# A change to a kernel

A Trainium2 kernel in raw Bass. Each change is traced through the code before it is run; then its result is given, and at the end why.

## The inputs

From the reference program:

~~~python
D_MODEL = 1024
BATCH = 1
SEQ = 1024
DEPTH = 1
GRID_W = 64
CTX_LEN = 256
RWKV_WIDTH = 512
RWKV_HEAD = 64
RWKV_HEADS = RWKV_WIDTH // RWKV_HEAD
DECAY_LORA = 32
AAA_LORA = 32
GATE_LORA = 96
DIFF_WIDTH = D_MODEL - RWKV_WIDTH
DIFF_HEAD = 64
DIFF_HEADS = DIFF_WIDTH // (2 * DIFF_HEAD)
D_FF = 2816
CONV_W = 3
Q_BLOCK = 128
ROPE_THETA = 10000.0
NORM_EPS = 1e-6
LN_X_EPS = 64e-5
SUBLN_EPS = 1e-5
ATTN_SCALE = DIFF_HEAD ** -0.5
RWKV_SPLITS = (RWKV_WIDTH, 2 * RWKV_WIDTH, 3 * RWKV_WIDTH,
               3 * RWKV_WIDTH + DECAY_LORA, 3 * RWKV_WIDTH + DECAY_LORA + AAA_LORA)
RWKV_COLS = 3 * RWKV_WIDTH + DECAY_LORA + AAA_LORA + GATE_LORA
DIFF_QK = DIFF_HEADS * 2 * DIFF_HEAD
DIFF_V = DIFF_HEADS * 2 * DIFF_HEAD
IN_COLS = RWKV_COLS + 2 * DIFF_QK + DIFF_V
DEPTH_2 = 2
N_META = 16
N_MIXERS = 2
N_CONV_LAYERS = (DEPTH_2 + 1) // 2
N_GLA_LAYERS = DEPTH_2 // 2
DN_ALPHA = (2 * DEPTH_2) ** 0.25
DN_BETA = (8 * DEPTH_2) ** -0.25
LN_EPS = 1e-5
RMS_EPS = 1e-6
def setup_inputs(seed=0):
    out = dict(first_inputs(seed))
    for name, value in second_inputs(seed + 1).items():
        if name != "x":
            out[name + "_2"] = value
    return out
def setup_inputs(seed=0):
    import zlib
    import numpy as np
    out = dict(_drawn_inputs(seed))
    spreads = {}
    factors = {'g_pre_mix': 2.872,
     'g_post_mix': 3.077,
     'g_pre_ffn': 2.941,
     'g_post_ffn': 3.453,
     'w2_fwd': 7.788,
     'a0_fwd': 8.0,
     'w2_bwd': 8.0,
     'a0_bwd': 8.0,
     'ln_x_w': 5.985,
     'ln_x_b': 8.0,
     'lam_k1': 3.397,
     'lam_q2': 8.0,
     'subln_w': 4.074,
     'ffn_conv_b': 4.678,
     'conv_b_in_2': 8.0,
     'conv_b_dw_2': 8.0,
     'conv_norm_g_2': 8.0,
     'conv_norm_b_2': 8.0,
     'conv_b_out_2': 3.739,
     'gla_b_a_2': 8.0,
     'gla_norm_g_2': 8.0}
    for name, (base, spread) in spreads.items():
        noise = np.random.default_rng([zlib.crc32(name.encode()), seed]).standard_normal(out[name].shape)
        drawn = base * np.exp(spread * noise) if base else spread * noise
        out[name] = jnp.asarray(drawn.astype(out[name].dtype))
    for name, factor in factors.items():
        out[name] = (out[name] * factor).astype(out[name].dtype)
    return out
~~~

## The kernel

This version passes the check below. Parts that the changes do not touch are left out, as marked.

~~~python
from contextlib import ExitStack
from concourse import mybir
F32 = mybir.dt.float32
I32 = mybir.dt.int32
ALU = mybir.AluOpType
ACT = mybir.ActivationFunctionType
AX = mybir.AxisListType
P = 128
BANK = 512
D = 1024
KD = D // P
SEQ, CTX, META = 1024, 256, 16
# ... lines 13 to 28 left out
SLOT = KD * 512
# ... lines 30 to 36 left out
    def then_inc(self, sem, by):
        return self
class Engine:
    def __init__(self, engine=None):
        self.e, self.covered = engine, {}
    def wait_ge(self, sem, value):
        if self.e is not None and self.covered.get(sem.name, 0) < value:
            self.covered[sem.name] = value
            self.e.wait_ge(sem, value)
    def dma_start(self, out, in_):
        return self.e.dma_start(out, in_) if self.e is not None else Unissued()
# ... lines 48 to 51 left out
    def activation(self, out, in_, func, scale=1.0, bias=0.0, accum=None):
        if self.e is None:
            return Unissued()
        kw = {} if accum is None else {"accum_out": accum}
        return self.e.activation(out, in_, func, bias=bias, scale=scale, **kw)
# ... lines 57 to 72 left out
    def reduce(self, out, a, op, negate=False):
        if self.e is None:
            return Unissued()
        return self.e.tensor_reduce(out, a, AX.X, op, negate=negate)
# ... lines 77 to 93 left out
class Signal:
# ... lines 95 to 97 left out
    def tick(self, *key):
        self.n += self.step
        if key:
            self.note(*key)
        return self.sem, self.step
# ... lines 103 to 105 left out
    def by(self, *key):
        return self.sem, self.at[key] if self.numbered else self.at.get(key, 0)
    def now(self):
        return self.sem, self.n
    def final(self):
        return self.sem, self.total
    def restart(self):
        self.total, self.n, self.numbered = self.n, 0, True
class Slots:
# ... lines 115 to 117 left out
    def restart(self):
        self.turn, self.held, self.taken = -1, [None] * len(self.views), set()
    def take(self, *key):
        self.turn = (self.turn + 1) % len(self.views)
        before, self.held[self.turn] = self.held[self.turn], key
        assert key not in self.taken, key
        self.taken.add(key)
        self.place[key] = self.turn
        return self.views[self.turn], self.ended.get(before, [])
    def view(self, *key):
        return self.views[self.place.get(key, 0)]
    def end(self, key, *signals):
        self.ended[key] = signals
# ... lines 131 to 137 left out
    def view(self, at, n, **shape):
        v = self.t[:, at:at + n]
        if shape:
            names = list(shape)
            v = v.rearrange("p (" + " ".join(names) + " rest) -> p " + " ".join(names) + " rest", **shape)
        return v
class Stage:
    def __init__(self, k, name):
        self.t, self.v, self.s, self.g = (k.new_signal(f"{name}_{e}_done") for e in ("tensor", "vector", "scalar", "pool"))
    def ends(self):
        return [x.final() for x in (self.t, self.v, self.s, self.g)]
# ... lines 149 to 151 left out
        self.nc, self.io, self.ctx = nc, io, ctx
        cols = 53200
        self.sb = Arena(ctx.enter_context(nc.sbuf_tensor("sbuf_all", [P, cols], F32)), cols)
# ... lines 155 to 158 left out
        self.bank = self.slots([self.ps[:, i * BANK:(i + 1) * BANK] for i in range(8)])
    def new_signal(self, name, by=1):
# ... lines 161 to 163 left out
    def dma(self, name):
        if name not in self.dmas:
            self.dmas[name] = self.new_signal(f"landed_{name}", 16)
        return self.dmas[name]
# ... lines 168 to 173 left out
def block_view(slot, n, k=KD):
    return slot[:, 0:k * n].rearrange("p (k n) -> p k n", n=n)
def load_block(K, sy, key, w, c0, n, k0=0, k=KD):
    slot, ended = K.weights.take(*key)
    for s in ended:
        sy.wait_ge(*s)
    got = K.dma(f"w{K.weights.place[key]}")
    src = w[k0 * P:(k0 + k) * P, c0:c0 + n].rearrange("(k p) n -> p k n", p=P)
    sy.dma_start(block_view(slot, n, k), src).then_inc(*got.tick(*key))
def open_block(K, eng, key, n, k=KD):
    eng.wait_ge(*K.dma(f"w{K.weights.place[key]}").by(*key))
    return block_view(K.weights.view(*key), n, k)
def open_bank(K, te, *key, ring=None):
    bank, ended = (ring or K.bank).take(*key)
# ... lines 188 to 214 left out
def opening_memory(K):
    sb, io = K.sb, K.io
    K.w_at = sb.at
    sb.take(3 * SLOT)
    K.weights = K.slots([sb.view(K.w_at + i * SLOT, SLOT) for i in range(3)])
    K.ident, K.ones = sb.take(P), sb.take(P)
    K.zero, K.spare = sb.view(42000, P), sb.view(42200, P * 7, m=7)
    K.staging = [sb.view(40000 + i * P, P) for i in range(7)]
    K.before_at = sb.at
    K.before, K.upto = sb.take(P), sb.take(P)
    K.later_at = sb.at
    K.later, K.from_ = sb.take(P), sb.take(P)
    K.level = {"upper": sb.take(P * 7, m=7), "lower": sb.take(P * 7, m=7)}
    K.heads = sb.take(P)
    K.groups = parameter_groups(io)
    total = sum(n for g in K.groups for _, _, n, _ in g)
    K.par = sb.take(total)
    K.col, K.par_at, K.group_at, at = {}, {}, [], 0
    for g in K.groups:
        K.group_at.append(at)
        for name, _, n, _ in g:
# ... lines 236 to 238 left out
    K.silu_c = sb.take(16).rearrange("p (k two) -> p k two", two=2)
    K.mod, K.modc = sb.take(48), sb.take(16)
    K.gs1, K.gs1c = sb.take(KD), sb.take(KD)
    K.hT_at = sb.at
    K.hT = sb.take(KD * ALL, k=KD)
    raw_at = 26200
    assert sb.at <= raw_at
    K.raw = sb.view(raw_at, 3 * 4 * D).rearrange("p (g i d) -> p g i d", g=3, i=4)
    K.raw_stat, K.raw_junk = sb.view(38500, 10), sb.view(38520, D)
# ... lines 248 to 253 stand in the diff
def opening_pool(K, ge):
    G = K.opening.g
    ge.memset(K.zero, 0.0).then_inc(*G.tick())
    ge.wait_ge(*G.now())
    ge.memset(K.ones, 1.0).then_inc(*G.tick())
    ge.wait_ge(*G.now())
    ge.select(K.ident, K.zero, [[-1, P]], 0, 1, ALU.not_equal, 1.0).then_inc(*G.tick("ident"))
    for out, step, mult, op in ((K.before, 1, -1, ALU.is_gt), (K.upto, 1, -1, ALU.is_ge), (K.later, -1, 1, ALU.is_gt),
# ... lines 262 to 283 left out
            ge.tt(out, out, order, ALU.mult).then_inc(*G.tick())
    ge.wait_ge(*G.now())
    ge.copy(K.heads, same[64]).then_inc(*G.tick())
def load_params(K, eng, g):
    n, got = 0, K.dma(f"params{g}")
    eng.wait_ge(*K.opening.v.by("cleared"))
    for _, ap, rows, width in K.groups[g]:
        eng.dma_start(K.staging[g][n:n + rows, 0:width], ap).then_inc(*got.tick())
        n += rows
# ... lines 293 to 323 stand in the diff
        for a, b, scale, shift in ((CTX, ALL, K.gs1, K.mod), (0, CTX, K.gs1c, K.modc)):
            x = K.hT[:, j, a:b]
            se.activation(x, x, ACT.Identity, scale=scale[:, j:j + 1], bias=shift[:, j:j + 1]).then_inc(*O.s.tick("first_norm", j, a))
def opening_vector(K, ve):
    O = K.opening
    V = O.v
    def params(g):
        n = K.group_at[g + 1] - K.group_at[g]
        ve.wait_ge(*O.t.by("params", g))
# ... lines 333 to 337 left out
    ve.wait_ge(*O.g.by("ident"))
    ve.reduce(K.pick, K.ident.rearrange("p (g n) -> p n g", n=32)[:, 0:2, :], ALU.add).then_inc(*V.tick("pick"))
    params(0)
    def scaled(g):
        n, s = K.row_groups[g][2], sum(x[2] for x in K.row_groups[:g])
        stat = K.raw_stat[:, s:s + n]
        ve.wait_ge(*O.s.by("squares", g))
        ve.wait_ge(*V.now())
        ve.ts(stat, stat, 1.0 / D, ALU.mult, 1e-6, ALU.add).then_inc(*V.tick("mean", g))
        ve.wait_ge(*O.s.by("root", g))
        ve.recip(stat, stat).then_inc(*V.tick())
        ve.wait_ge(*V.now())
        for i in range(n):
            row = K.raw[:, g, i, :]
            ve.ts(row, row, K.raw_stat[:, s + i:s + i + 1], ALU.mult).then_inc(*V.tick("rows", g))
    def modulation(block):
        row = K.mod_row[block % 2]
        ve.wait_ge(*O.t.by("mod", block))
        if block >= 2:
            ve.wait_ge(*O.t.by("mod_turned", block - 2))
        ve.copy(row, K.bank.view("mod", block)).then_inc(*V.tick("mod_row", block))
        K.bank.end(("mod", block), V.now())
    def mod_turned(block):
        cols = slice(4 * block, 4 * block + 4)
        b2 = K.bank.view("mod_turned", block)[:, 0:8].rearrange("p (j two) -> p j two", two=2)
        ve.wait_ge(*O.t.by("mod_turned", block))
        for to, n in ((K.mod, 0), (K.modc, 1)):
            ve.tt(to[:, cols], b2[:, :, n], K.col["b_mod"][:, cols], ALU.add).then_inc(*V.tick())
        K.bank.end(("mod_turned", block), V.now())
    def turned(g):
        _, _, n, col = K.row_groups[g]
        for j in range(0, KD, 2):
            key = ("rows", g, j)
            ve.wait_ge(*O.t.by(*key))
# ... lines 372 to 388 stand in the diff
    mod_turned(3)
    ve.wait_ge(*V.now())
    ve.stt(K.gs1, K.mod[:, 8:16], 1.0, K.col["g_pre_mix"], ALU.add, ALU.mult).then_inc(*V.tick())
    ve.stt(K.gs1c, K.modc[:, 8:16], 1.0, K.col["g_pre_mix"], ALU.add, ALU.mult).then_inc(*V.tick("mod_ready"))
    ve.wait_ge(*V.now())
    for j in range(0, KD, 2):
        for a, b, scale, shift in ((CTX, ALL, K.gs1, K.mod), (0, CTX, K.gs1c, K.modc)):
            x = K.hT[:, j, a:b]
            ve.ts(x, x, scale[:, j:j + 1], ALU.mult, shift[:, j:j + 1], ALU.add).then_inc(*V.tick("first_norm", j, a))
def opening_tensor(K, te):
    O = K.opening
    def params(g):
        n = K.group_at[g + 1] - K.group_at[g]
        te.wait_ge(*K.dma(f"params{g}").final())
        te.wait_ge(*O.g.by("ident"))
# ... lines 404 to 416 stand in the diff
        for j in range(4):
            done = te.matmul(bank[:, 2 * j:2 * j + 2], K.mod_row[block % 2][:, j * P:(j + 1) * P], K.pick)
        done.then_inc(*O.t.tick("mod_turned", block))
    def rows(g):
        n = K.row_groups[g][2]
        te.wait_ge(*O.v.by("rows", g))
        for j in range(KD):
            bank = open_bank(K, te, "rows", g, j)
            for i in range(n):
# ... lines 426 to 450 stand in the diff
    sb = K.sb
    K.yd_at = sb.at
    K.ydT = sb.take(4 * SEQ, h=4)
    K.q, K.k = sb.take(4 * SEQ, h=4), sb.take(4 * ALL, h=4)
    K.v = sb.take(10 * DIFF, i=10)
    at = sb.at
    K.cos, K.sin = sb.take(SEQ), sb.take(SEQ)
    K.rot = [sb.take(BANK), sb.take(BANK)]
    sb.at = at
    K.lam = sb.take(8)
    K.p0, K.p1 = [sb.take(ALL) for _ in range(3)], [sb.take(ALL) for _ in range(2)]
    K.pT = sb.take(ALL)
    K.stats = sb.take(4 * 16)
    K.ssq = sb.take(32)
    K.sq_junk = sb.take(P)
    K.o_rows = K.ydT.rearrange("p h (i e) -> p h i e", e=P)
    K.scores = [K.ps[:, 0:ALL], K.ps[:, ALL:2 * ALL]]
    K.turn_bank = {0: K.ps[:, 6 * BANK:7 * BANK], 4: K.ps[:, 7 * BANK:8 * BANK], 8: K.ps[:, 5 * BANK:5 * BANK + 256]}
    K.weigh_bank = K.ps[:, 5 * BANK + 256:5 * BANK + 384]
    K.score_done = K.new_signal("softmax_score_done")
    K.yd_dram = K.nc.dram_tensor("yd_spill", (P, 4, SEQ), F32).ap()
    sb.at = K.yd_at
# ... lines 473 to 476 left out
def heads_tensor(K, te):
    H, hT = K.heads_, K.hT
    te.wait_ge(*K.opening.g.final())
    def rows(k, a, b):
        te.wait_ge(*(K.opening.s if k % 2 else K.opening.v).by("first_norm", k, CTX))
        return hT[:, k, CTX + a:CTX + b]
    w = open_block(K, te, ("q",), 512)
# ... lines 484 to 488 left out
    K.weights.end(("q",), H.t.now())
    for e in (K.opening.v, K.opening.s):
        te.wait_ge(*e.final())
    w = open_block(K, te, ("k",), 512)
    for j in range(4):
        for s, (a, b) in enumerate(SPANS):
            bank = open_bank(K, te, "k", j, s)
            product(te, bank[:, 0:b - a], lambda k: w[:, k, j * P:(j + 1) * P], lambda k: hT[:, k, a:b],
                    KD).then_inc(*H.t.tick("k", j, s))
    K.weights.end(("k",), H.t.now())
    w = open_block(K, te, ("v",), 512)
    for i in range(10):
        bank = open_bank(K, te, "v", i)
        product(te, bank, lambda k: hT[:, k, i * P:(i + 1) * P], lambda k: w[:, k, :], KD).then_inc(*H.t.tick("v", i))
    K.weights.end(("v",), H.t.now())
def heads_scalar(K, se):
    H = K.heads_
# ... lines 506 to 509 left out
    def turned(n):
        for half in range(2):
            x, rot, _ = rope_views(K, n, half)
            if n >= 4:
                se.wait_ge(*H.v.by("k", n - 4))
            se.wait_ge(*H.s.by("qk", n))
            if n:
                se.wait_ge(*H.v.by("rope", n - 1, half))
            for at in range(0, P, 64):
                se.activation(rot[at:at + 32, :], x[at + 32:at + 64, :], ACT.Copy, scale=-1.0).then_inc(*H.s.tick())
                se.activation(rot[at + 32:at + 64, :], x[at:at + 32, :], ACT.Copy).then_inc(*H.s.tick("rope", n, half))
    for j in range(4):
        for s in range(2):
            se.wait_ge(*H.t.by("q", j, s))
            se.activation(K.q[:, j, s * 512:(s + 1) * 512], K.bank.view("q", j, s), ACT.Copy,
                          scale=HEAD ** -0.5).then_inc(*H.s.tick("qk", j))
            K.bank.end(("q", j, s), H.s.now())
    for j in range(4):
        a, b = SPANS[1]
        se.wait_ge(*H.t.by("k", j, 1))
        se.activation(K.k[:, j, a:b], K.bank.view("k", j, 1), ACT.Copy).then_inc(*H.s.tick("qk", 4 + j))
        K.bank.end(("k", j, 1), H.s.now())
        turned(j)
    for i in range(10):
        se.wait_ge(*H.t.by("v", i))
        se.activation(K.v[:, i, :], K.bank.view("v", i), ACT.Copy).then_inc(*H.s.tick())
# ... lines 536 to 538 left out
def heads_vector(K, ve):
    H = K.heads_
    for s in K.opening.ends():
        ve.wait_ge(*s)
    def rope(n):
        ve.wait_ge(*K.dma("rope").final())
# ... lines 545 to 567 left out
def softmax_tensor(K, te):
# ... lines 569 to 584 left out
        for g, bank in K.turn_bank.items():
# ... lines 586 to 598 left out
    for n in range(last + 3):
# ... lines 600 to 608 left out
        if n == last + 1:
            te.wait_ge(*A.s.by("exp", last, 0))
            te.wait_ge(*A.s.by("exp", last, 1))
            K.bank.turn = -1
# ... lines 613 to 617 left out
    bank = open_bank(K, te, "yd", h, g)
# ... lines 619 to 627 left out
def softmax_vector(K, ve):
# ... lines 629 to 642 left out
        for part, written, col in TOPS:
# ... lines 644 to 665 left out
    def head_rows(h, g):
        ssq = K.ssq[:, h * NT:(h + 1) * NT]
        if g == 0:
            ve.wait_ge(*A.s.by("root", h))
# ... lines 670 to 699 left out
def softmax_scalar(K, se):
    A = K.softmax
    S = A.s
# ... lines 703 to 706 left out
    def exp(n, m):
# ... lines 708 to 714 left out
        se.activation(to, K.scores[m], ACT.Exp, bias=s_[:, 6 + m:7 + m], accum=s_[:, 8 + m:9 + m]).then_inc(*S.tick("exp", n, m))
    def turned(n):
        if n:
            se.wait_ge(*A.t.by("weigh", n - 1))
        for g, bank in K.turn_bank.items():
            w = min(4, 10 - g)
            se.wait_ge(*A.t.by("turns", n, g))
            se.activation(K.pT[:, g * P:(g + w) * P], bank, ACT.Copy).then_inc(*S.tick("turned", n, g))
    def weighed(n):
# ... lines 724 to 728 left out
        se.activation(o, K.weigh_bank, ACT.Copy, scale=softmax_stats(K, n)[:, 10:11]).then_inc(*S.tick("weighed", n))
        se.wait_ge(*S.now())
        se.activation(K.sq_junk, o, ACT.Square, accum=K.ssq[:, h * NT + i:h * NT + i + 1]).then_inc(*S.tick("squared", n))
    def head_root(h):
        ssq = K.ssq[:, h * NT:(h + 1) * NT]
        se.wait_ge(*A.v.by("mean_square", h))
        se.activation(ssq, ssq, ACT.Sqrt).then_inc(*S.tick("root", h))
# ... lines 736 to 746 left out
    se.wait_ge(*A.v.final())
# ... lines 748 to 753 left out
def project_memory(K):
    sb = K.sb
    K.vht = sb.take(20 * 256, i=20, j=4)
    K.wa, K.gl = sb.take(ALL), sb.take(SEQ)
    K.rkv = sb.take(8 * ALL, j=4, w=2)
    K.rk_pair = [K.rkv[:, 0], K.rkv[:, 1]]
    K.rwkv_keep = sb.at - 4 * ALL
    K.vfeats = K.rkv[:, 2:4].rearrange("p j w t -> p (j w) t")
    K.raws = K.slots([sb.take(ALL + 3) for _ in range(2)])
    at = K.rwkv_keep + 4 * ALL + 3 * LANE
    K.chunk_mask = [sb.view(at + 256 * d, 256) for d in range(2)]
    K.half_level = [sb.view(at + 512 + 384 * d, 384, m=6) for d in range(2)]
    K.reset = sb.view(K.before_at, 256)
    K.half_ident, K.minus_ident = sb.view(K.later_at, 64), sb.view(K.later_at + 64, 64)
    K.mod_acc = sb.view(at - 512, 512)
    K.rw_blocks = K.slots([K.weights.views[1], K.weights.views[0]])
    K.mod_blocks = K.slots(K.weights.views[2:3])
    K.rk_dram = K.nc.dram_tensor("rk_spill", (P, 2, 2, ALL), F32).ap()
def project_tensor(K, te):
    J, hT = K.project, K.hT
# ... lines 774 to 785 left out
        bank = open_bank(K, te, "mod_sum", block)
# ... lines 787 to 790 left out
    def low_rank(name, s):
        _, c0, m = next(x for x in LOWRANK if x[0] == name)
        a, b = RSPANS[s]
        bank = open_bank(K, te, name, s)
        product(te, bank[0:m, 0:b - a], lambda k: w[:, k, c0:c0 + m], lambda k: hT[:, k, a:b],
                KD).then_inc(*J.t.tick(name, s))
    K.bank.turn = -1
# ... lines 798 to 803 left out
    te.wait_ge(*K.softmax.s.final())
# ... lines 805 to 808 left out
    for n, (part, j) in enumerate(PROJECTED):
        if j == 0:
            w = open_project_block(K, te, ("rw", part), RW)
        for s, (a, b) in enumerate(RSPANS):
            bank = open_bank(K, te, "rw", part, j, s)
            product(te, bank[:, 0:b - a], lambda k: w[:, k, j * P:(j + 1) * P], lambda k: hT[:, k, a:b],
# ... lines 815 to 824 left out
def project_scalar(K, se):
    J = K.project
    for s in (*K.softmax.ends(), K.dma("spill_yd").final()):
        se.wait_ge(*s)
    def raw_rows(m, *key):
        raw, ended = K.raws.take(*key)
        for x in ended:
            se.wait_ge(*x)
        for s, (a, b) in list(enumerate(RSPANS))[FIRST_SPAN.get(key[0], 0):]:
            se.wait_ge(*J.t.by(*key, s))
            se.activation(raw[0:m, raw_columns(s)], K.bank.view(*key, s)[0:m, 0:b - a],
                          ACT.Copy).then_inc(*J.s.tick("raw", *key))
            K.bank.end((*key, s), J.s.now())
    def turn_values(j):
        for c0 in range(0, 20, 8):
            n = min(8, 20 - c0)
            se.wait_ge(*J.t.by("values", j, c0))
            se.activation(K.vht[:, c0:c0 + n, j, :], K.bank.view("values", j, c0)[:, 0:n * 64].rearrange("p (n f) -> p n f", f=64),
                          ACT.Copy).then_inc(*J.s.tick())
            K.bank.end(("values", j, c0), J.s.now())
    se.wait_ge(*J.g.by("pads"))
    for name, _, m in LOWRANK:
# ... lines 847 to 856 left out
def project_vector(K, ve):
    J = K.project
    for s in (*K.softmax.ends(), K.dma("spill_yd").final()):
        ve.wait_ge(*s)
    def conv(dst, raw, taps, m, with_ctx, *key):
        pieces = ([(1, CTX, 0)] if with_ctx else []) + [(CTX + 2, SEQ, CTX if with_ctx else 0)]
        for at, n, to in pieces:
            out = dst[0:m, to:to + n]
            ve.wait_ge(*J.v.now())
            ve.ts(out, raw[0:m, at:at + n], taps[1], ALU.mult).then_inc(*J.v.tick())
            ve.wait_ge(*J.v.now())
            ve.stt(out, raw[0:m, at - 1:at - 1 + n], taps[0], out, ALU.mult, ALU.add).then_inc(*J.v.tick())
            ve.wait_ge(*J.v.now())
            ve.stt(out, raw[0:m, at + 1:at + 1 + n], taps[2], out, ALU.mult, ALU.add).then_inc(*J.v.tick(*key))
# ... lines 871 to 883 left out
    def mod_sum(block):
        cols = slice(4 * block, 4 * block + 4)
        ve.wait_ge(*J.t.by("mod_sum", block))
        ve.tt(K.mod[:, cols], K.bank.view("mod_sum", block)[:, 0:4], K.col["b_mod"][:, cols], ALU.add).then_inc(*J.v.tick())
        K.bank.end(("mod_sum", block), J.v.now())
    for name, _, m in LOWRANK:
        taps = [K.col[f"{name}{t}"][0:m, 0:1] for t in range(3)]
        ve.wait_ge(*J.s.by("raw", name))
        conv(K.wa if name == "lconv" else K.gl, K.raws.view(name), taps, m, name == "lconv", "lowrank", name)
        K.raws.end((name,), J.v.now())
    for n, (part, j) in enumerate(PROJECTED):
# ... lines 895 to 897 left out
        ve.wait_ge(*J.s.by("raw", "rw", part, j))
# ... lines 899 to 905 left out
def project_pool(K, ge):
# ... lines 907 to 909 left out
    for raw in K.raws.views:
        for n in (0, CTX + 1, ALL + 2):
            ge.memset(raw[:, n:n + 1], 0.0).then_inc(*G.tick("pads"))
    for d, (strict, with_own) in enumerate(((K.before, K.upto), (K.later, K.from_))):
        for h, rows in enumerate(HALVES):
            for part, mask in enumerate((strict, with_own)):
                src = mask[rows, h * 64:(h + 1) * 64]
                ge.wait_ge(*G.now())
                ge.ts(K.chunk_mask[d][rows, part * 64:(part + 1) * 64], src, -1.0, ALU.mult).then_inc(*G.tick())
                ge.wait_ge(*G.now())
                ge.copy(K.chunk_mask[d][rows, 128 + part * 64:192 + part * 64], src).then_inc(*G.tick())
# ... lines 921 to 924 left out
    for h, rows in enumerate(HALVES):
        src = K.ident[rows, h * 64:(h + 1) * 64]
        ge.wait_ge(*G.now())
        ge.copy(K.half_ident[rows, :], src).then_inc(*G.tick())
        ge.wait_ge(*G.now())
        ge.ts(K.minus_ident[rows, :], src, -1.0, ALU.mult).then_inc(*G.tick())
# ... lines 931 to 937 left out
def project_sync(K, sy):
    sy.wait_ge(*K.heads_.t.final())
    w_in, w_mod = K.io["w_in"][0], K.io["w_mod"][0]
    def inputs(key, c0, n):
# ... lines 942 to 944 left out
        src = w_in[:, c0:c0 + n].rearrange("(k p) n -> p k n", p=P)
        sy.dma_start(block_view(slot, n), src).then_inc(*K.dma(f"rw_block{K.rw_blocks.place[key]}").tick(*key))
    def modulation(block):
# ... lines 948 to 950 left out
        src = w_mod[:, block * 512:(block + 1) * 512].rearrange("(k p) n -> p k n", p=P)
        sy.dma_start(block_view(slot, 512), src).then_inc(*K.dma("mod_block").tick(block))
# ... lines 953 to 956 left out
    for block in range(5, 8):
        modulation(block)
    inputs(("rw", 1), RW, RW)
    for block in range(8, 12):
# ... lines 961 to 1069 left out
    for name, (_, _, after) in steps.items():
# ... lines 1071 to 1081 left out
        e, ns, _ = steps[name]
        end = PACE * (4 * name[1] + name[2]) if name[0] == "pass" else PACE * 4 * len(GROUPS)
# ... lines 1084 to 1118 left out
        end = ends[name] = free[e] = start + steps[name][1]
# ... lines 1120 to 1132 left out
    sb = K.sb
    sb.at = K.w_at
    K.yacc = sb.take(16 * 256, i=16, j=4)
    K.kk = sb.take(ALL)
    K.lora = sb.take(2 * RW, d=2)
    K.g2 = sb.take(RW)
    K.state = [sb.take(C) for _ in range(2)]
    K.kept, K.used = sb.take(C), [sb.take(C) for _ in range(2)]
    K.bonus = sb.take(16 * 4, i=16)
    K.omka, K.rkh = sb.take(4), sb.take(4)
    K.key_norm = sb.take(20)
    K.gains = [sb.take(3 * NC) for _ in range(2)]
    K.turn_level = [[sb.take(4 * C, u=4) for _ in SCAN_LEVELS] for _ in range(2)]
# ... lines 1146 to 1153 left out
    sb.at = K.hT_at
    K.work = [sb.take(ALL) for _ in range(4)]
    K.factors = [factor_memory()]
    assert sb.at <= K.hT_at + KD * ALL
    sb.at = K.rwkv_keep
    K.factors.append(factor_memory())
    big = lambda: sb.take(1024)
    K.lanes = [lane_memory(big, big, lambda: sb.take(512)) for _ in range(3)]
    sb.at += 2 * 256 + 2 * 384
    K.lanes.append(lane_memory(lambda: split[0], lambda: split[1], lambda: sb.take(512)))
    K.first_inverse = [K.level["lower"][:, 2 * d:2 * d + 2, :].rearrange("p m (u x) -> p (m u) x", u=2) for d in range(2)]
    K.scan_bank = K.slots([K.ps[:, i * BANK:(i + 1) * BANK] for i in range(4)])
    K.scan_bank.ended = K.bank.ended
    K.used_bank, K.state_bank = K.ps[:, 4 * BANK:4 * BANK + C], K.ps[:, 5 * BANK:5 * BANK + C]
    K.out_bank = K.slots([K.ps[:, i * BANK:i * BANK + 4 * C] for i in (6, 7)])
    K.order = scan_orders()
# ... lines 1170 to 1180 left out
    return max(signals, key=lambda x: x[1])
# ... lines 1182 to 1184 left out
def scan_tensor(K, te):
    N = K.scan
    T, V, S = N.t, N.v, N.s
# ... lines 1188 to 1190 left out
        K.scan_bank.held[n] = K.bank.held[n]
    def open_scan(*key):
        return open_bank(K, te, *key, ring=K.scan_bank)
    for kind, *at in K.order["t"]:
# ... lines 1195 to 1210 left out
        elif kind == "gates":
# ... lines 1212 to 1214 left out
            te.wait_ge(*K.dma("lora").final())
# ... lines 1216 to 1267 left out
        elif kind == "level_de":
# ... lines 1269 to 1271 left out
            turn, old = K.turn_level[d][li - 1], K.first_inverse[d] if li == 1 else g["E"]
            te.wait_ge(*latest(V.by("turn", gi, li), V.by("mirror", gi, li - 1)))
# ... lines 1274 to 1333 left out
def scan_vector(K, ve):
    N = K.scan
    T, V, S, G = N.t, N.v, N.s, N.g
# ... lines 1337 to 1346 left out
    for kind, *at in K.order["v"]:
        if kind == "keys":
            j, = at
            if j >= 2:
                ve.wait_ge(*K.dma(f"load_rk{j - 2}").final())
# ... lines 1352 to 1393 left out
        elif kind == "centre":
# ... lines 1395 to 1397 left out
            if s == 1:
                ve.wait_ge(*K.dma("spill_rk").final())
# ... lines 1400 to 1493 left out
        elif kind == "turn":
# ... lines 1495 to 1502 left out
            ve.predicated(K.turn_level[d][li - 1], K.half_level[d][:, li, :].bitcast(I32).unsqueeze(1).broadcast_to([P, 4, C]),
                          by_unit(K.scan_bank.view("level_y", gi, li)[:, 0:256])).then_inc(*V.tick("turn", gi, li))
# ... lines 1505 to 1525 left out
def scan_scalar(K, se):
    N = K.scan
    T, V, S = N.t, N.v, N.s
    lw, cc, t1, aa = K.work
    se.wait_ge(*K.project.t.final())
    c3 = cc.rearrange("p (n t) -> p n t", t=C)
    for kind, *at in K.order["s"]:
        if kind == "key_squares":
# ... lines 1534 to 1537 left out
            se.activation(t1, K.kk, ACT.Square).then_inc(*S.tick("key_squares", j))
        elif kind == "key_roots":
# ... lines 1540 to 1543 left out
            se.activation(K.key_norm, K.scan_bank.view("key_norms", j)[:, 0:20], ACT.Sqrt).then_inc(*S.tick("key_roots", j))
# ... lines 1545 to 1580 left out
        elif kind == "turned_out":
            gi, pair = at
            se.wait_ge(*T.by("turned", gi, pair))
            se.activation(K.lanes[gi % LANES]["T"][:, 2 * pair:2 * pair + 2, :],
                          K.scan_bank.view("turned", gi, pair).rearrange("p (u x) -> p u x", u=2),
                          ACT.Copy).then_inc(*S.tick("turned_out", gi, pair))
            K.scan_bank.end(("turned", gi, pair), S.now())
        elif kind == "de_out":
# ... lines 1589 to 1591 left out
            se.activation(K.lanes[gi % LANES][to], by_unit(K.scan_bank.view("level_de", gi, li)[:, 0:256]),
                          ACT.Copy).then_inc(*S.tick("de_out", gi, li))
            K.scan_bank.end(("level_de", gi, li), S.now())
        elif kind == "solve_out":
            gi, = at
            se.wait_ge(*T.by("solve", gi))
            se.activation(K.lanes[gi % LANES]["T"][:, :, 0:64], by_unit(K.scan_bank.view("solve", gi)[:, 0:256]),
                          ACT.Copy).then_inc(*S.tick("solve_out", gi))
            K.scan_bank.end(("solve", gi), S.now())
        elif kind == "used":
            gi, ci = at
            se.wait_ge(*T.by("take", gi, ci))
            se.activation(K.used[ci % 2], K.used_bank, ACT.Copy).then_inc(*S.tick("used", gi, ci))
# ... lines 1605 to 1611 left out
        elif kind == "put_out":
# ... lines 1613 to 1615 left out
            se.activation(K.yacc[:, n0 - 4:n0, j, :], by_unit(K.out_bank.view("out", gi)), ACT.Copy).then_inc(*S.tick("put_out", j))
            K.out_bank.end(("out", gi), S.now())
def scan_pool(K, ge):
    scan_start(K, ge)
    for side in (*K.turn_level, K.first_inverse):
        for turn in side:
            ge.copy(turn, K.half_ident.unsqueeze(1).broadcast_to([P, 4, C])).then_inc(*K.scan.g.tick("turn_levels"))
def scan_sync(K, sy):
    V = K.scan.v
    sy.wait_ge(*K.dma("spill_rk").final())
# ... lines 1626 to 1629 left out
    sb = K.sb
    sb.at = K.hT_at
    K.yrT = sb.take(4 * SEQ, j=4)
    at = K.rwkv_keep + 200
    sb.at = at + 8192
    K.lnw, K.lnb = sb.take(256), sb.take(256)
    stat = sb.take(128)
    K.y_mean, K.y_var = stat[:, 0:64], stat[:, 64:128]
    K.bv = sb.take(4096, i=16, j=4)
    K.mix_gain = sb.take(KD)
    K.y_sq = sb.t[:, at:at + 4096].rearrange("p (g f) -> p g f", f=HEAD)
    K.gateT = sb.view(at + 4096, 4 * SEQ, j=4)
    K.y_heads = K.yacc.rearrange("p n j f -> p (n j) f")
# ... lines 1643 to 1653 left out
def scanout_norm(K, ve, half):
# ... lines 1655 to 1657 left out
    y, sq, mean, var = K.y_heads[:, g], K.y_sq[:, g], K.y_mean[:, g], K.y_var[:, g]
# ... lines 1659 to 1661 left out
    ve.reduce(mean, y, ALU.add).then_inc(*V.tick())
    ve.wait_ge(*V.now())
    ve.ts(mean, mean, 1.0 / HEAD, ALU.mult).then_inc(*V.tick())
    ve.wait_ge(*V.now())
    ve.tt(y, y, spread(mean), ALU.subtract).then_inc(*V.tick("centred", half))
    ve.wait_ge(*Q.s.by("squares", half))
# ... lines 1668 to 1670 left out
    ve.wait_ge(*Q.s.by("root", half))
# ... lines 1672 to 1674 left out
    ve.wait_ge(*K.dma("lnx").final())
# ... lines 1676 to 1690 left out
def scanout_vector(K, ve):
    for s in K.scan.ends():
        ve.wait_ge(*s)
    ve.tt(K.mix_gain, K.mod[:, 16:24], K.col["g_post_mix"], ALU.mult).then_inc(*K.scanout.v.tick("mix_gain"))
    scanout_norm(K, ve, 0)
def scanout_scalar(K, se):
# ... lines 1697 to 1701 left out
        for h, rows in enumerate(HALVES):
            se.dma_start(to[rows, :].rearrange("p (j f) -> p j f", f=HEAD),
                         both[:, h].partition_broadcast(HEAD)[:, 0]).then_inc(*K.dma("lnx").tick())
    for half in range(2):
        for j in range(4):
            se.wait_ge(*Q.t.by("gate", half, j))
            se.activation(K.gateT[:, j, half * 512:(half + 1) * 512], K.bank.view("gate", half, j),
                          ACT.Copy).then_inc(*Q.s.tick("gate", half, j))
# ... lines 1710 to 1714 left out
def scanout_squares(K, se, half):
    Q, g = K.scanout, y_groups(half)
    se.wait_ge(*Q.v.by("centred", half))
    se.activation(K.y_sq[:, g], K.y_heads[:, g], ACT.Square).then_inc(*Q.s.tick("squares", half))
    se.wait_ge(*Q.v.by("variance", half))
    se.activation(K.y_var[:, g], K.y_var[:, g], ACT.Sqrt).then_inc(*Q.s.tick("root", half))
# ... lines 1721 to 1736 left out
        bank = open_bank(K, te, "y_turned", half, j)
# ... lines 1738 to 1743 left out
    sb = K.sb
    sb.at = K.hT_at + 4 * SEQ
    K.ydT2 = sb.take(4 * SEQ, h=4)
    K.h2T_at = K.hT_at + KF * L2
    K.mix_y = sb.take(NT * D, i=NT)
# ... lines 1749 to 1775 left out
def mix_tensor(K, te):
# ... lines 1777 to 1779 left out
    def turn(g, a, b):
# ... lines 1781 to 1810 left out
    def turned(g):
        for j in range(0, KD, 2):
            ve.wait_ge(*M.t.by("h2", g, j))
            ve.ts(K.h2T[:, j, g * 512:(g + 1) * 512], K.bank.view("h2", g, j), K.gs2[:, j:j + 1], ALU.mult,
                  sh2[:, j:j + 1], ALU.add).then_inc(*V.tick())
            K.bank.end(("h2", g, j), V.now())
# ... lines 1817 to 1848 left out
def mix_scalar(K, se):
# ... lines 1850 to 1862 left out
    def turned(g):
        se.wait_ge(*M.v.by("gs2"))
        for j in range(1, KD, 2):
            se.wait_ge(*M.t.by("h2", g, j))
            se.activation(K.h2T[:, j, g * 512:(g + 1) * 512], K.bank.view("h2", g, j), ACT.Identity,
                          scale=K.gs2[:, j:j + 1], bias=sh2[:, j:j + 1]).then_inc(*S.tick())
            K.bank.end(("h2", g, j), S.now())
    for i in range(NT):
        for n in range(2):
            se.wait_ge(*M.v.by("out", i, n))
            se.wait_ge(*S.now())
            se.activation(K.mix_junk, y[:, i, n * 512:(n + 1) * 512], ACT.Square,
                          accum=K.mix_ssq[:, n * NT + i:n * NT + i + 1]).then_inc(*S.tick("squares", i))
# ... lines 1876 to 1979 left out
def up_vector(K, ve):
# ... lines 1981 to 2006 left out
    def conv(p, half):
        tile = p + half * KF
        raw, out = K.up_raws[half], (K.cv, K.cg)[half]
# ... lines 2010 to 2074 left out
def down_memory(K):
# ... lines 2076 to 2083 left out
    K.x2_dram = K.nc.dram_tensor("x2_spill", (P, NT, D), F32).ap()
# ... lines 2085 to 2147 left out
    def turned(i):
        m, col = (META, 0) if i < 0 else (P, META + i * P)
        ve.wait_ge(*W.t.by("hc", i, 0))
        if i >= 0:
            ve.wait_ge(*W.t.by("down", i, 1))
        ve.copy(K.hcT[:, 0:4, col:col + m],
                hc_bank(K, i, 0)[:, 0:4 * m].rearrange("p (k t) -> p k t", k=4)).then_inc(*V.tick("hc_out", i))
        K.bank.end(("hc", i, 0), V.now())
# ... lines 2156 to 2175 left out
def down_scalar(K, se):
# ... lines 2177 to 2180 left out
    def squares(i, n):
        se.wait_ge(*W.v.by("down", i, n))
        se.wait_ge(*S.now())
        se.activation(K.down_junk, y[:, i, n * 512:(n + 1) * 512], ACT.Square,
                      accum=K.down_ssq[:, n * NT + i:n * NT + i + 1]).then_inc(*S.tick("squares", i, n))
    def turned(i):
        m, col = (META, 0) if i < 0 else (P, META + i * P)
        se.wait_ge(*W.t.by("hc", i, 1))
        se.activation(K.hcT[:, 4:8, col:col + m],
                      hc_bank(K, i, 1)[:, 0:4 * m].rearrange("p (k t) -> p k t", k=4), ACT.Copy).then_inc(*S.tick("hc_out", i))
        K.bank.end(("hc", i, 1), S.now())
# ... lines 2192 to 2400 left out
def conformer_vector(K, ve):
# ... lines 2402 to 2455 left out
    def mean(i):
# ... lines 2457 to 2481 left out
    def turned(i):
        cols, m = (slice(0, META), META) if i == NT else (slice(META + i * P, META + (i + 1) * P), P)
        ve.wait_ge(*C.t.by("h1", i, 0))
        ve.copy(K.h1T[:, 0:4, cols],
                h1_ring(K, i).view("h1", i, 0)[:, 0:4 * m].rearrange("p (k t) -> p k t", k=4)).then_inc(*V.tick("h1_out", i))
        h1_ring(K, i).end(("h1", i, 0), V.now())
    def rows(at):
        i = OUT_TILES[at]
        _, m = row_tile(i)
        x = K.conf_rows.view(i)
        ve.wait_ge(*K.dma(f"load_x2_{i % 3}").by(i))
        ve.wait_ge(*K.dma("conformer_norm").final())
        for n in range(2):
            r = x[0:m, n * 512:(n + 1) * 512]
            ve.wait_ge(*V.now())
            ve.stt(r, r, DN_ALPHA, K.brow[0:m, n * 512:(n + 1) * 512], ALU.mult, ALU.add).then_inc(*V.tick())
            ve.wait_ge(*C.t.by("out", i, n))
            ve.wait_ge(*V.now())
            ve.tt(r, r, K.conf_out_banks.view("conf_out", i, n)[0:m, :], ALU.add).then_inc(*V.tick())
            K.conf_out_banks.end(("conf_out", i, n), V.now())
        layer_norm_vector(K, ve, C, i, x[0:m, :], K.grow, K.lrow, m).then_inc(*V.tick("h1", i))
        if at:
            turned(OUT_TILES[at - 1])
# ... lines 2505 to 2526 left out
def conformer_scalar(K, se):
    C = K.conf
    T, V, S = C.t, C.v, C.s
    def load(i):
# ... lines 2531 to 2533 left out
        src, m = (K.io["meta_2"], META) if i == NT else (K.x2_dram[:, i, :], P)
# ... lines 2535 to 2575 left out
    def squares(n):
        a, b = NORM[n]
        se.wait_ge(*V.by("centred", n))
        se.wait_ge(*T.by("h_done"))
        se.activation(K.conf_sq[:, :, a:b], K.conv[:, :, a:b], ACT.Square).then_inc(*S.tick("squares", n))
# ... lines 2581 to 2585 left out
    def root(n):
        a, b = NORM[n]
        se.wait_ge(*V.by("variance", n, "span"))
        se.activation(K.conf_rs[:, a:b], K.conf_rs[:, a:b], ACT.Sqrt).then_inc(*S.tick("root", n, "span"))
    def silu(n):
# ... lines 2591 to 2596 left out
    def turned(at):
        i = OUT_TILES[at]
        cols, m = row_tile(i)
        se.wait_ge(*T.by("h1", i, 1))
        if at == 0:
            se.wait_ge(*T.by("h_done"))
        se.activation(K.h1T[:, 4:8, cols], h1_ring(K, i).view("h1", i, 1)[:, 0:4 * m].rearrange("p (k t) -> p k t", k=4),
                      ACT.Copy).then_inc(*S.tick("h1_out", i))
        h1_ring(K, i).end(("h1", i, 1), S.now())
        K.conf_rows.end((i,), T.by("h1", i, 1), *([] if i == NT else [K.dma(f"spill_h1_{i % 3}").by(i)]))
        if at + 3 <= NT:
            load(OUT_TILES[at + 3])
    def rows(at):
        i = OUT_TILES[at]
        layer_norm_scalar(K, se, C, i, row_tile(i)[1])
        if at:
            turned(at - 1)
# ... lines 2614 to 3221 left out
def kernel(**inputs):
# ... lines 3223 to 3229 left out
    for name, a in given.items():
        arrays[f"in_{name}"] = a
        io[name] = nc.dram_tensor(f"in_{name}", a.shape, mybir.dt.from_np(a.dtype), kind="ExternalInput").ap()
    io["out"] = nc.dram_tensor("out_y", (1, SEQ, D), F32, kind="ExternalOutput").ap()
# ... lines 3234 to 3236 left out
~~~

## The check

Each version is built for the chip and then run in the instruction-level simulator with its race detector on. The run must end, and the outputs must be finite and agree with the reference within bounds. A version can fail by a data race, a semaphore race, a deadlock, NaN or inf, wrong values, a read of memory that it has not written, or a refusal by the build. The simulator fills memory that was never written with NaN and refuses most reads of bytes that still belong to an earlier tile.

## Change 1, to the kernel above

~~~diff
--- before.py
+++ after.py
@@ -248,6 +248,7 @@
     K.mod_row = [sb.view(43200 + i * 512, 512) for i in range(2)]
     K.silu_wide = sb.view(44300, KD * 32, k=KD)
     K.pick = sb.view(44560, 2)
+    K.mod_last = sb.view(44800, SLOT)
     x = io["x"][0].rearrange("(i p) d -> p i d", p=P)
     cx = io["ctx"][0].rearrange("(i p) d -> p i d", p=P)
     K.row_groups = [(cx, 0, 2, 0), (x, 0, 4, CTX), (x, 4, 4, CTX + 512)]
@@ -293,31 +294,39 @@
 def opening_scalar(K, se):
     O = K.opening
     load_params(K, se, 0)
-    for g, (src, i0, n, _) in enumerate(K.row_groups):
-        se.dma_start(K.raw[:, g, 0:n, :], src[:, i0:i0 + n, :]).then_inc(*K.dma(f"rows{g}").tick())
+    def squares(g):
+        n, s = K.row_groups[g][2], sum(x[2] for x in K.row_groups[:g])
+        se.wait_ge(*K.dma(f"rows{g}").final())
+        for i in range(n):
+            se.wait_ge(*O.s.now())
+            se.activation(K.raw_junk, K.raw[:, g, i, :], ACT.Square,
+                          accum=K.raw_stat[:, s + i:s + i + 1]).then_inc(*O.s.tick("squares", g))
+    def root(g):
+        n, s = K.row_groups[g][2], sum(x[2] for x in K.row_groups[:g])
+        se.wait_ge(*O.v.by("mean", g))
+        se.activation(K.raw_stat[:, s:s + n], K.raw_stat[:, s:s + n], ACT.Sqrt).then_inc(*O.s.tick("root", g))
+    def turned(g):
+        _, _, n, col = K.row_groups[g]
+        for j in range(1, KD, 2):
+            key = ("rows", g, j)
+            se.wait_ge(*O.t.by(*key))
+            se.activation(K.hT[:, j, col:col + n * P], K.bank.view(*key)[:, 0:n * P], ACT.Copy).then_inc(*O.s.tick("turned", j))
+            K.bank.end(key, O.s.now())
+    squares(0)
     se.wait_ge(*O.v.by("params", 0))
     se.activation(K.silu_c[:, :, 0], K.col["c"], ACT.Silu).then_inc(*O.s.tick())
     se.wait_ge(*O.s.now())
     se.activation(K.silu_c[:, :, 1], K.col["c_ctx"], ACT.Silu).then_inc(*O.s.tick())
     se.wait_ge(*O.s.now())
     se.activation(K.silu_wide[:, :, 0:2], K.silu_c, ACT.Copy).then_inc(*O.s.tick("silu"))
-    s = 0
-    for g, (_, _, n, _) in enumerate(K.row_groups):
-        s0 = s
-        for i in range(n):
-            se.wait_ge(*K.dma(f"rows{g}").final())
-            se.wait_ge(*O.s.now())
-            se.activation(K.raw_junk, K.raw[:, g, i, :], ACT.Square,
-                          accum=K.raw_stat[:, s:s + 1]).then_inc(*O.s.tick("squares", g))
-            s += 1
-        se.wait_ge(*O.v.by("mean", g))
-        se.activation(K.raw_stat[:, s0:s], K.raw_stat[:, s0:s], ACT.Sqrt).then_inc(*O.s.tick("root", g))
-    for g, (_, _, n, col) in enumerate(K.row_groups):
-        for j in range(1, KD, 2):
-            key = ("rows", g, j)
-            se.wait_ge(*O.t.by(*key))
-            se.activation(K.hT[:, j, col:col + n * P], K.bank.view(*key)[:, 0:n * P], ACT.Copy).then_inc(*O.s.tick("turned", j))
-            K.bank.end(key, O.s.now())
+    root(0)
+    squares(1)
+    root(1)
+    turned(0)
+    turned(1)
+    squares(2)
+    root(2)
+    turned(2)
     se.wait_ge(*O.v.by("mod_ready"))
     for j in range(1, KD, 2):
         se.wait_ge(*O.s.by("turned", j))
@@ -372,17 +381,17 @@
             ve.copy(K.hT[:, j, col:col + n * P], K.bank.view(*key)[:, 0:n * P]).then_inc(*V.tick("turned", j))
             K.bank.end(key, V.now())
     scaled(0)
+    turned(0)
+    scaled(1)
+    turned(1)
+    scaled(2)
     modulation(0)
+    turned(2)
     mod_turned(0)
-    scaled(1)
     modulation(1)
-    turned(0)
     mod_turned(1)
-    scaled(2)
     modulation(2)
-    turned(1)
     mod_turned(2)
-    turned(2)
     for g in range(1, len(K.groups)):
         params(g)
     modulation(3)
@@ -404,13 +413,19 @@
         bank = open_bank(K, te, "params", g)
         te.transpose(bank[:, 0:n], K.staging[g][0:n, :], K.ident[0:n, 0:n]).then_inc(*O.t.tick("params", g))
     def modulation(block):
-        w = open_block(K, te, ("mod", block), 512)
+        te.wait_ge(*O.s.by("silu"))
+        if block < 3:
+            w = open_block(K, te, ("mod", block), 512)
+        else:
+            te.wait_ge(*K.dma("mod_last").final())
+            w = block_view(K.mod_last, 512)
         bank = open_bank(K, te, "mod", block)
         for k in range(KD):
             group = bank[32 * (k % 4):32 * (k % 4) + 32, :]
             done = te.matmul(group, K.silu_wide[:, k, :], w[:, k, :], k < 4, k >= 4)
         done.then_inc(*O.t.tick("mod", block))
-        K.weights.end(("mod", block), O.t.now())
+        if block < 3:
+            K.weights.end(("mod", block), O.t.now())
     def mod_turned(block):
         te.wait_ge(*O.v.by("mod_row", block))
         bank = open_bank(K, te, "mod_turned", block)
@@ -426,25 +441,28 @@
                 done = te.transpose(bank[:, i * P:(i + 1) * P], K.raw[:, g, i, j * P:(j + 1) * P], K.ident)
             done.then_inc(*O.t.tick("rows", g, j))
     params(0)
-    te.wait_ge(*O.s.by("silu"))
+    rows(0)
+    rows(1)
     modulation(0)
+    rows(2)
     mod_turned(0)
     modulation(1)
-    rows(0)
     mod_turned(1)
     modulation(2)
-    rows(1)
     mod_turned(2)
-    rows(2)
     for g in range(1, len(K.groups)):
         params(g)
     modulation(3)
     mod_turned(3)
 def opening_sync(K, sy):
-    for b in range(4):
+    for g, (src, i0, n, _) in enumerate(K.row_groups):
+        sy.dma_start(K.raw[:, g, 0:n, :], src[:, i0:i0 + n, :]).then_inc(*K.dma(f"rows{g}").tick())
+    for b in range(3):
         load_block(K, sy, ("mod", b), K.io["w_mod"][0], b * 512, 512)
     for g in range(1, len(K.groups)):
         load_params(K, sy, g)
+    src = K.io["w_mod"][0][:, 3 * 512:4 * 512].rearrange("(k p) n -> p k n", p=P)
+    sy.dma_start(block_view(K.mod_last, 512), src).then_inc(*K.dma("mod_last").tick())
 WORK = [(h, i) for h in range(4) for i in range(NT)]
 ROPES = [("q", 0, i) for i in range(4)] + [("k", CTX, i) for i in range(4)]
 def attention_memory(K):
~~~

### Trace

1. Hunks in order.
- Memory: adds `K.mod_last = sb.view(44800, SLOT)`, SLOT = 8*512 = 4096 columns.
- `opening_scalar`: the three `rows{g}` DMAs leave this queue. `squares`, `root` and `turned` become functions, run in the order squares0, silu, root0, squares1, root1, turned0, turned1, squares2, root2, turned2.
- `opening_vector`: order is scaled0, turned0, scaled1, turned1, scaled2, modulation0, turned2, then mod_turned0 and the rest.
- `opening_tensor` modulation: waits on `silu`; block 3 reads `K.mod_last` behind semaphore `mod_last`; `K.weights.end` only for blocks 0 to 2.
- `opening_tensor` order: params0, rows0, rows1, mod0, rows2, mod_turned0, mod1, mod_turned1, mod2, mod_turned2, other params, mod3, mod_turned3.
- `opening_sync`: row DMAs first, three weight blocks, params, then the `mod_last` DMA.

2. Does the new view fit and miss the other opening buffers? It spans 44800 to 48896, below 53200. Neighbours are raw 26200 to 38488, raw_stat 38500, raw_junk 38520 to 39544, staging 40000 to 40896, zero 42000, spare 42200 to 43096, mod_row 43200 to 44224, silu_wide 44300 to 44556 and pick 44560 to 44562. None reaches 44800. The allocation itself does not grow.

3. Who writes `mod_last` before its read? `sy.dma_start(block_view(K.mod_last, 512), src).then_inc(*K.dma("mod_last").tick())` fills all 8*512 columns from w_mod columns 1536 to 2048. That is one increment of 16, and the tensor engine waits for `.final()`, which is 16. The Trainium skill's DMA page says the full 16 means that all data has landed. This is the only DMA on that semaphore, so no other increments can meet the wait.

4. Does the weight ring still protect its slots? Formerly mod blocks took slots 0, 1, 2, 0 and q, k, v took 1, 2, 0. Now mod takes 0, 1, 2; with the printed head order q, k, v, those take 0, 1, 2. `load_block` waits on the end of the previous holder, so q waits for mod 0, k for mod 1 and v for mod 2, each ended by a tensor tick. Semaphore w0 reaches 16 with mod 0 and 32 with q; q is issued only after the matmuls of mod 0 finish, so the wait for 16 is met only by mod 0. Project reuses the views after `sy.wait_ge(*K.heads_.t.final())`, which covers all three slots whatever their numbering.

5. Can the new order deadlock over the 8 PSUM banks? Numbering the takes: params0 is 0, rows0 is 1..8, rows1 is 9..16, mod0 is 17, rows2 is 18..25, mod_turned0 is 26, mod1 27, mod_turned1 28, mod2 29, mod_turned2 30. Take n needs take n-8 drained.
- rows0 j=7 (8) needs params0, which vector `params(0)` drains first of all. The other rows0 takes are first uses. Their data needs V `rows`,0, from squares0, mean0, root0. Scalar reaches root0 after silu, which needs only V `params`,0, also earlier. No cycle.
- rows1 j (9+j) needs rows0 j. Even j comes from vector turned0. Odd j comes from scalar turned0, behind root1, which needs vector mean1 in scaled1. Vector reaches scaled1 after turned0, which needs only rows0 even j; rows0 needs no scalar drain. This closes.
- Vector turned1 waits for rows1 even j; tensor can issue them once scalar turned0 has run, and scalar turned0 does not wait for vector turned1.

6. Later takes. Scalar turned1 needs rows1 odd j; then squares2, then root2 against mean2. Vector has passed turned1 and is in scaled2, so this meets. mod0 (17) needs rows1 j=0, drained by vector turned1, plus silu, long done. rows2 j=7 (25) needs mod0 drained. Could vector sit in turned2 before draining mod0? No: `modulation(0)` precedes `turned(2)`. mod_turned0 (26) needs rows2 j=0 and mod_row 0; mod1 (27) needs rows2 j=1 from scalar turned2. mod_turned1 (28) needs mod_row 1, and mod2 (29) needs rows2 j=3. Vector then alternates mod_turned and modulation in the same order as tensor. At the tail, vector and tensor both place the remaining params before modulation 3. No cycle appears.

7. Is the total number of takes changed? The same keys are taken, and the last ones keep their order (params, mod3, mod_turned3). The ring turn handed to the heads stage is therefore unchanged.

8. Same-engine hazards on scalar. squares writes `raw_junk` repeatedly, with `se.wait_ge(*O.s.now())` before each. root0 reads `raw_stat` columns 0:2 after V `mean`,0, which itself waited for squares0. squares1 writes columns 2:6, and squares2 columns 6:10, disjoint from what vector recip still touches for an earlier group. The first_norm reads on odd j wait for `O.s.by("turned", j)`, whose last tick is still in group 2.

9. Same-engine hazards on vector. mod_turned0 reads `K.col["b_mod"]`. It is not preceded by its own `V.now()`, but `scaled` has several waits on `V.now()` after `params(0)`, and three scaled calls now precede it. `gs1` has its wait on `V.now()`; so has first_norm, which covers the even-j copies. mod_row 0 is rewritten by modulation 2 only after tensor `mod_turned`,0. Closed.

10. Do moved row DMAs lose an order? They write `K.raw`, untouched before. `squares(g)` waits `K.dma(f"rows{g}").final()` on scalar; vector's in-place scaling waits for squares g and root g; tensor waits for V `rows`,g. Three groups have three separate semaphores. Closed.

11. Does moving the silu wait into modulation expose `silu_wide`? params and rows do not read it. Every modulation waits for silu before its first matmul. mod_turned reads pick after `O.v.by("mod_row", block)`, and the pick tick is earlier on vector than any mod_row.

12. Later owners of 44800 to 48896. Printed attention sizes put `K.cos` at yd_at + 4096 + 4096 + 5120 + 5120 = yd_at + 18432. yd_at is at least 25312 plus the parameter columns and at most 26200 by the assert, so cos starts at 44632 or lower. cos, sin and rot then overlap mod_last. Can the rope load overwrite it while mod 3 reads? The rope issue and its waits are left out. Formerly v's load waited for mod 3, now only for mod 2, so an order inherited through that wait would be gone. Against that, the old `silu_wide` and `pick` (to 44562) also overlap cos unless the parameters number 818 columns or more. An overlap with pick requires waiting for mod_turned 3, later than mod 3. Vector's later accesses are printed as waiting on `K.opening.ends()`, and the tensor final tick covers the reads of mod_last. Nothing printed shows a missing wait.

13. Weighing. Bank order, weight slots, stats and row loads all close. The riskiest new access is the mod 3 read of `K.mod_last`: its fill is closed by `te.wait_ge(*K.dma("mod_last").final())`, while its later overwrite by the rope load rests on left-out waits. A race there is the one remaining possibility; the forecast is a pass.

Verdict before the run: it passes the check (chance of passing: 77 in 100).

### Result

The version failed with a data race.

~~~text
RaceCondition: Single-core race (core 0)
WRITE(sbuf_all) without proper synchronization with prior op READ(sbuf_all) which is DVE instruction #1636, but this WRITE is only synchronized with DVE instructions through #1634. The current op is SDMA packets on HWDGE queue of SP (qSPDynamicHW) engines 0,1,2,3,4,5,6,7,8,9,10,11,12,13,14,15 (#64 on engine 0).
Prior Instruction I-18408 : DVE TensorReduce out=[dt.float32@sbuf_all_set+47409:[[53200, 128], [1, 16]]] in=[dt.float32@sbuf_all_set:[[53200, 128], [64, 16], [1, 64]]] op=AluOpType.add axis=AxisListType.X negate=False  update:S[scanout_vector_done]++1
Current Instruction I-142 :  SP DMACopy wait:S[scanout_pool_done]>=4 out=[dt.float32@sbuf_all_set:[[53200, 128], [512, 8], [1, 512]]] in=[dt.float32@in_w_out_set:[[1024, 128], [131072, 8], [1, 512]]] queue=qSPDynamicHW mode=Copy oob_is_err=True cce_op=AluOpType.bypass single_packet=False ant_dge_precooked=True  update:S[landed_w0]+=16
~~~

## Trying a fix

The current op's line names the SP write of w_out, counted on `landed_w0`: slot 0. The prior line names DVE's `ve.reduce(mean, y, ALU.add)` in `scanout_norm`, reading `sbuf_all` from column 0. `K.yacc` is 16*256 = 4096 columns from `K.w_at`, exactly slot 0. Formerly mod 0 to 3 and q, k, v made seven takes, so the next used slot 1, outside `K.yacc`. The change's `for b in range(3):` leaves six, hence slot 0. Step 4 checked this shift only up to project. The write waits for `scanout_pool_done` at 4, which likely suited slot 1. The ring's turn has to be restored. Advancing it in `opening_sync` also returns q, k and v to slots 1, 2, 0 and every later block to its old place.

~~~diff
--- before.py
+++ after.py
@@ -464,4 +464,5 @@
     src = K.io["w_mod"][0][:, 3 * 512:4 * 512].rearrange("(k p) n -> p k n", p=P)
     sy.dma_start(block_view(K.mod_last, 512), src).then_inc(*K.dma("mod_last").tick())
+    K.weights.turn += 1
 WORK = [(h, i) for h in range(4) for i in range(NT)]
 ROPES = [("q", 0, i) for i in range(4)] + [("k", CTX, i) for i in range(4)]
~~~

After mod 2 the turn is 2; raised to 3, the next take gives slot 1. q, k and v then wait for mod 1, mod 2 and mod 0, and w_out starts in slot 1 as before. Semaphore values follow their keys. No space or bank take is added. The skipped take could matter through an order inherited from mod 3, for which v's load does not wait. A second race hidden behind this one, late in the kernel, is possible but less likely. Chance of passing: 88 in 100.

The patched version passed the check.

The pass confirms that restoring the ring's turn keeps the first w_out load off `K.yacc`; the patched version was not run on a chip. It removes this overlap, so it cures the fault and adds no wait instruction. Slot 1 shares its columns with `K.kk` and other scan tensors; what orders the load after their uses rests on left-out lines. `K.mod_last`, the row moves and the new order stay. Given up: q's load waits for mod 1 instead of mod 0. That w_out is the ring's next take after v rests on left-out lines.

## Why change 1 failed

The rule comes from the message: a write must be ordered after a prior read of the same bytes. `take` returns only the end of the slot's previous ring holder, here q, and knows nothing of `yacc`. Before the change, the ring's rotation alone kept this load off slot 0.

A chip is exposed too: the Trainium skill's architecture overview calls unsynced concurrent access to the same memory a real hazard, and W_out could replace values not yet reduced (not run).

The trace in hindsight. Step 4 stopped too early. It correctly worked out that q, k, v moved from 1, 2, 0 to 0, 1, 2, then closed with "covers all three slots whatever their numbering". That holds for project, but step 4 did not follow the numbering on to the ring's later loads. Step 7 checked the turn handed on by the bank ring, but no step did so for the weight ring.

The printed code shows what step 4 left out: `sb.at = K.w_at` followed by `K.yacc = sb.take(16 * 256, i=16, j=4)` lays other data over the ring.

Step 13 is false where it lists the weight slots among the parts that close, and where it calls a race in the rope overwrite of `K.mod_last` the one remaining possibility. No run reported that race, and the patched version has the same `mod_last` view; there v takes slot 0, whose last opening holder is mod 0, so the ring does not make v's load wait for mod 3 either.

To carry over. When a change alters how many blocks are taken from a rotating ring, carry the final turn forward to later users and compare each slot with the tensors laid over the ring's memory, since the ring waits only for its own former holders.
